# A change to a kernel

A Trainium2 kernel in Tile. Each change is traced through the code before it is run; then its result is given, and at the end why.

## The inputs

From the reference program:

~~~python
D_MODEL = 1024
BATCH = 1
SEQ = 512
DEPTH = 2
HEAD_DIM = 64
A_HEADS = 8
B_HEADS = 4
DILATED_CONFIGS = ((128, 1), (512, 4), (2048, 16))
MAX_WINDOW = 2048
Q_BLOCK = 128
A_WIDTH = A_HEADS * HEAD_DIM
B_QK_WIDTH = B_HEADS * 2 * HEAD_DIM
B_V_WIDTH = B_HEADS * 2 * HEAD_DIM
ATTN_IN = 3 * A_WIDTH + 2 * B_QK_WIDTH + B_V_WIDTH
ATTN_OUT = A_WIDTH + B_V_WIDTH
ATTN_SPLITS = (A_WIDTH, 2 * A_WIDTH, 3 * A_WIDTH, 3 * A_WIDTH + B_QK_WIDTH, 3 * A_WIDTH + 2 * B_QK_WIDTH)
LRU_WIDTH = D_MODEL
LRU_BLOCKS = 8
LRU_BLOCK_WIDTH = LRU_WIDTH // LRU_BLOCKS
LRU_C = 8.0
REC_CONV = 4
FFN_DIM = 3 * D_MODEL
FFN_CONV = 3
N_EVEN = (DEPTH + 1) // 2
N_ODD = DEPTH // 2
NORM_EPS = 1e-6
NEG_INF = -1e30
kernel_name = "hybrid_dilated_diff_rglru_convffn"
~~~

The reference program's inputs, by name, type and shape:

~~~text
x: float32 [1, 512, 1024]
attn_norm: float32 [1, 1024]
attn_w_in: float32 [1, 1024, 3072]
attn_w_out: float32 [1, 1024, 1024]
a_q_norm: float32 [1, 64]
a_k_norm: float32 [1, 64]
b_q_norm: float32 [1, 64]
b_k_norm: float32 [1, 64]
b_sub_norm: float32 [1, 128]
b_lam_q1: float32 [1, 64]
b_lam_k1: float32 [1, 64]
b_lam_q2: float32 [1, 64]
b_lam_k2: float32 [1, 64]
rec_norm: float32 [1, 1024]
rec_w_in: float32 [1, 1024, 2048]
rec_conv_w: float32 [1, 4, 1024]
rec_conv_b: float32 [1, 1024]
rec_gate_a_w: float32 [1, 8, 128, 128]
rec_gate_a_b: float32 [1, 1024]
rec_gate_x_w: float32 [1, 8, 128, 128]
rec_gate_x_b: float32 [1, 1024]
rec_a_param: float32 [1, 1024]
rec_w_out: float32 [1, 1024, 1024]
ffn_norm: float32 [2, 1024]
ffn_w_up: float32 [2, 1024, 6144]
ffn_conv_w: float32 [2, 3, 6144]
ffn_conv_b: float32 [2, 6144]
ffn_w_down: float32 [2, 3072, 1024]
~~~

## The kernel

This version passes the check below.

~~~python
import math
from contextlib import ExitStack
from functools import partial
import numpy as np
import concourse.bass as bass
import concourse.tile as tile
from concourse import mybir
from concourse.masks import make_identity
from concourse._compat import with_exitstack
F32 = mybir.dt.float32
F32R = mybir.dt.float32r
AF = mybir.ActivationFunctionType
ALU = mybir.AluOpType
AX = mybir.AxisListType
PSUM = bass.MemoryType.PSUM
P = 128
S = 512
D = 1024
KC = D // P
NB = S // P
FF = 3072
NJ = FF // P
HD = 64
NT = 8
ORDER = (4, 5, 6, 7, 0, 1, 2, 3)
BATCHES = ((0, 1), (2,), (3,))
PLACES = dict(qk=9, sc=(12, 14, 16), tr=(18.5, 20.7, 23.5, 25.2), step=1, out=27.3, norm=29)
LAST = dict(qk=7.5, sc=(9.8, 10.5, 11.2), tr=(12.7, 13.4, 14.2, 15), step=0.35, out=16.2, norm=18)
OUT_GROUP = 0.65
TOK = 17
EARLY = 4
V_BUFS = 3
WARM = 8
EPS = 1e-6
LAM_INIT = 0.8 - 0.6 * math.exp(-0.3 * 0)
SLOPES = [float(np.float32(2.0 ** (-8.0 * (h + 1) / 12))) for h in range(12)]
C_ATTN_G = 0
C_FFN_G = (8, 16)
C_REC_G = 24
C_AQ, C_AK, C_BQ, C_BK, C_BS = 32, 33, 34, 35, 36
C_RCW = 37
C_RCB = 69
C_GAB = 77
C_GXB = 85
C_AP = 93
C_FCW = (101, 293)
C_FCB = (245, 437)
NPAR = 485
@with_exitstack
def trunk(
    ctx: ExitStack,
    tc: tile.TileContext,
    xT: bass.AP,
    par: bass.AP,
    lamv: bass.AP,
    dist: bass.AP,
    w_att: bass.AP,
    w_ao: bass.AP,
    w_up: bass.AP,
    w_dn: bass.AP,
    w_ri: bass.AP,
    w_rg: bass.AP,
    w_ro: bass.AP,
    outT: bass.AP,
):
    nc = tc.nc
    V, A, T, G = nc.vector, nc.scalar, nc.tensor, nc.gpsimd
    const = ctx.enter_context(tc.tile_pool(name="const", bufs=1))
    rawp = ctx.enter_context(tc.tile_pool(name="rawp", bufs=4))
    whp = ctx.enter_context(tc.tile_pool(name="whp", bufs=4))
    wlp = ctx.enter_context(tc.tile_pool(name="wlp", bufs=4))
    xp = ctx.enter_context(tc.tile_pool(name="xp", bufs=1))
    actp = ctx.enter_context(tc.tile_pool(name="actp", bufs=1))
    mm = ctx.enter_context(tc.tile_pool(name="mm", bufs=4, space=PSUM))
    pa = ctx.enter_context(tc.tile_pool(name="pa", bufs=4, space=PSUM))
    uid = [0]
    def nm(s):
        uid[0] += 1
        return f"{s}{uid[0]}"
    def bank(s):
        return pa.tile([P, S], F32, tag="pa", name=nm(s))
    def split(src, n=1024):
        hi = whp.tile([P, n], F32R, tag="wh", name=nm("wh"))
        A.copy(hi, src)
        lo = wlp.tile([P, n], F32R, tag="wl", name=nm("wl"))
        V.tensor_tensor(lo, src, hi.bitcast(F32), ALU.subtract)
        return hi, lo
    def load(ap, n=1024, parts=1):
        raw = rawp.tile([P, n], F32, tag="raw", name=nm("raw"))
        for i in range(parts):
            c = slice(i * n // parts, (i + 1) * n // parts)
            nc.sync.dma_start(raw[:, c], ap[:, c])
        return raw
    def wunit(ap, n=1024):
        return split(load(ap, n), n)
    def mm3(out, wh, wl, xh, xl, first, last, order=lambda ins: ins):
        order(T.matmul(out, wh, xh, start=first, stop=False))
        order(T.matmul(out, wh, xl, start=False, stop=False))
        return order(T.matmul(out, wl, xh, start=False, stop=last))
    def mean_rows(name, hi, x, lo):
        A.copy(hi, x)
        V.tensor_tensor(lo, x, hi.bitcast(F32), ALU.subtract)
        ps = bank(name)
        return ps, lambda order: (order(T.matmul(ps, ones_r, hi, start=True, stop=False)),
                                  order(T.matmul(ps, ones_r, lo, start=False, stop=True)))
    todo = []
    ready = []
    AHEAD = 2
    def prefetch(n):
        while todo and len(ready) < n:
            ready.append(wunit(*todo.pop(0)))
    def next_unit():
        prefetch(AHEAD + 1)
        return ready.pop(0)
    last_mm = [None]
    def job(xs, order=range(KC)):
        wh, wl = next_unit()
        ps = mm.tile([P, S], F32, tag="mm", name=nm("mm"))
        for i, k in enumerate(order):
            c = slice(k * P, (k + 1) * P)
            last_mm[0] = mm3(ps, wh[:, c], wl[:, c], xs[k][0], xs[k][1], i == 0, i == KC - 1)
        return ps
    A.preload_act_table_set("natural_log_exp_and_others")
    pt = const.tile([P, NPAR], F32, name="pt")
    A.dma_start(pt[:, :KC], par[:, :KC])
    ident = const.tile([P, P], F32, name="ident")
    make_identity(nc, ident)
    oneb = const.tile([P, 1], F32, name="oneb")
    V.memset(oneb, 1.0 / P)
    ones_r = const.tile([P, P], F32R, name="ones_r")
    V.tensor_copy(ones_r, oneb.to_broadcast([P, P]))
    ones = const.tile([P, P], F32, name="ones")
    V.memset(ones, 1.0 / P)
    epsb = const.tile([P, 1], F32, name="epsb")
    V.memset(epsb, EPS)
    tinyb = const.tile([P, 1], F32, name="tinyb")
    V.memset(tinyb, 1e-30)
    def col(c, n=1):
        return pt[:, c : c + n]
    def rsqrt_small(pool, v, n):
        y = pool.tile([P, n], F32, tag="rsy", name=nm("rsy"))
        A.activation(y, v, AF.Ln)
        A.activation(y, y, AF.Exp, scale=-0.5)
        t = pool.tile([P, n], F32, tag="rst", name=nm("rst"))
        V.tensor_tensor(t, y, y, ALU.mult)
        V.tensor_tensor(t, t, v, ALU.mult)
        V.tensor_scalar(t, t, -0.5, 1.5, ALU.mult, ALU.add)
        V.tensor_tensor(y, y, t, ALU.mult)
        return y
    def softplus_setup():
        sp = const.tile([P, KC], F32, name="sp")
        e = const.tile([P, KC], F32, name="sp_e")
        z = const.tile([P, KC], F32, name="sp_z")
        z2 = const.tile([P, KC], F32, name="sp_z2")
        pa = col(C_AP, KC)
        V.tensor_scalar(z, pa, -1.0, None, ALU.mult)
        V.tensor_tensor(e, pa, z, ALU.max)
        A.activation(e, e, AF.Exp, scale=-1.0)
        V.tensor_scalar(sp, z, 0.0, None, ALU.max)
        V.tensor_scalar(z2, e, 2.0, None, ALU.add)
        V.reciprocal(z2, z2)
        V.tensor_tensor(z, e, z2, ALU.mult)
        V.tensor_tensor(z2, z, z, ALU.mult)
        V.tensor_scalar(e, z2, 2.0 / 17, 2.0 / 15, ALU.mult, ALU.add)
        for n in (13, 11, 9, 7, 5, 3, 1):
            V.tensor_tensor(e, e, z2, ALU.mult)
            V.tensor_scalar(e, e, 2.0 / n, None, ALU.add)
        V.tensor_tensor(e, e, z, ALU.mult)
        V.tensor_tensor(sp, sp, e, ALU.add)
        sp8 = const.tile([P, KC], F32, name="sp8")
        V.tensor_scalar(sp8, sp, 8.0, None, ALU.mult)
        spm8 = const.tile([P, KC], F32, name="spm8")
        V.tensor_scalar(spm8, sp, -8.0, None, ALU.mult)
        return sp8, spm8
    lru = []
    with ExitStack() as actx:
        ap1 = actx.enter_context(tc.tile_pool(name="ap1", bufs=1))
        ap2 = actx.enter_context(tc.tile_pool(name="ap2", bufs=2))
        smp = actx.enter_context(tc.tile_pool(name="smp", bufs=2))
        tiny = actx.enter_context(tc.tile_pool(name="tiny", bufs=4))
        xs = []
        x_acc = [None]
        def x_split(raw, cs):
            for c in cs:
                src = raw[:, (c % 2) * S : (c % 2 + 1) * S]
                hi = xp.tile([P, S], F32R, tag=f"xh{c}", name=nm("xh"))
                last = A.activation(hi, src, AF.Copy, scale=col(C_ATTN_G + c))
                lo = xp.tile([P, S], F32R, tag=f"xl{c}", name=nm("xl"))
                V.scalar_tensor_tensor(lo, src, col(C_ATTN_G + c), hi.bitcast(F32), ALU.mult, ALU.subtract)
                xs.append((hi, lo))
            return last
        def x_square(raw, cs):
            for c in cs:
                sq = smp.tile([P, S], F32, tag="sq", name=nm("xsq"))
                A.activation(sq, raw[:, (c % 2) * S : (c % 2 + 1) * S], AF.Square)
                if c == 0:
                    x_acc[0] = sq
                else:
                    acc = smp.tile([P, S], F32, tag="sm3", name=nm("xacc"))
                    V.tensor_tensor(acc, x_acc[0], sq, ALU.add)
                    x_acc[0] = acc
        dist_a = ap1.tile([P, S], F32, tag="da", name="dist_a")
        dist_b = ap1.tile([P, S], F32, tag="db", name="dist_b")
        lnc = ap1.tile([P, S], F32, tag="lnc", name="lnc")
        rstd = const.tile([P, NB], F32, name="rstd")
        eterm = const.tile([P, NB], F32, name="eterm")
        gq = const.tile([P, 4], F32, name="gq")
        lam = const.tile([P, 1], F32, name="lam")
        def small_setup():
            nc.sync.dma_start(dist_a, dist[0])
            nc.sync.dma_start(lnc, dist[1])
            nc.sync.dma_start(dist_b, dist[2])
            lv = smp.tile([P, 4 * HD], F32, tag="sq", name="lv")
            nc.sync.dma_start(lv, lamv)
            lp = smp.tile([P, 2, HD], F32, tag="sq", name="lp")
            V.tensor_tensor(lp[:, 0], lv[:, 0:HD], lv[:, HD : 2 * HD], ALU.mult)
            V.tensor_tensor(lp[:, 1], lv[:, 2 * HD : 3 * HD], lv[:, 3 * HD :], ALU.mult)
            ls = ap1.tile([P, 2], F32, tag="ls", name="ls")
            V.tensor_reduce(ls, lp, axis=AX.X, op=ALU.add)
            A.activation(ls, ls, AF.Exp)
            V.tensor_tensor(lam, ls[:, 1:2], ls[:, 0:1], ALU.subtract)
            V.tensor_scalar(lam, lam, LAM_INIT, None, ALU.subtract)
        def q_gains():
            V.tensor_scalar(gq[:, 0:1], col(C_AQ), HD ** -0.5, None, ALU.mult)
            V.tensor_copy(gq[:, 1:2], col(C_AK))
            V.tensor_scalar(gq[:, 2:3], col(C_BQ), HD ** -0.5, None, ALU.mult)
            V.tensor_copy(gq[:, 3:4], col(C_BK))
        def token_stats(acc):
            ps = bank("tok")
            for b in range(NB):
                pe(T.matmul(ps[:, b : b + 1], acc[:, b * P : (b + 1) * P], ones[:, :1], start=True, stop=True))
            ssq = tiny.tile([P, NB], F32, tag="ssq", name="ssq")
            V.tensor_scalar(ssq, ps[:, :NB], P / D, EPS, ALU.mult, ALU.add)
            y = rsqrt_small(tiny, ssq, NB)
            V.tensor_copy(rstd, y)
            V.tensor_scalar(eterm, ssq, EPS, None, ALU.mult)
        CW = 3 * P
        setup_mark = [None]
        tiles = [{} for _ in ORDER]
        def pe(ins):
            return tc.keep_in_program_order(ins)
        def first_tile():
            xr = [ap2.tile([P, 13 * P], F32, tag=("pth", "ptl")[u % 2], name=nm("xr"))[:, : 2 * S] for u in range(4)]
            wr = [rawp.tile([P, 2 * CW], F32, tag="raw", name=nm("raw")) for u in range(4)]
            for u in range(4):
                for j in range(2 if u == 0 else 1):
                    cx, cw = (slice(j * S, (j + 1) * S), slice(j * CW, (j + 1) * CW)) if u == 0 else (slice(None),) * 2
                    nc.sync.dma_start(xr[u][:, cx], xT[u][:, cx])
                    nc.sync.dma_start(wr[u][:, cw], w_att[ORDER[0], u][:, cw])
            nc.sync.dma_start(pt[:, KC:], par[:, KC:])
            units = []
            for u in range(4):
                if u:
                    x_split(xr[u], (2 * u, 2 * u + 1))
                    units.append(split(wr[u], 2 * CW))
                    with tc.issue_after(last.ins):
                        x_square(xr[u - 1], (2 * u - 2, 2 * u - 1))
                    continue
                wh = whp.tile([P, 2 * CW], F32R, tag="wh", name=nm("wh"))
                wl = wlp.tile([P, 2 * CW], F32R, tag="wl", name=nm("wl"))
                for j in range(2):
                    cw = slice(j * CW, (j + 1) * CW)
                    last = x_split(xr[0], (j,))
                    with tc.issue_after(last.ins):
                        last = A.copy(wh[:, cw], wr[0][:, cw])
                    V.tensor_tensor(wl[:, cw], wr[0][:, cw], wh[:, cw].bitcast(F32), ALU.subtract)
                units.append((wh, wl))
            x_square(xr[3], (6, 7))
            return units
        def group(n, u, b):
            t = tiles[n]
            if b == 0:
                if u == 0:
                    t["banks"] = [mm.tile([P, S], F32, tag="mm", name=nm("pj")) for _ in range(NB)]
                if n == 0:
                    if u == 0:
                        t["units"] = first_tile()
                    t["w"] = t["units"][u]
                    prefetch(min(u, 2))
                else:
                    t["w"] = next_unit()
            wh, wl = t["w"]
            tb = slice(b * P, (b + 1) * P)
            o = t["banks"][b][:, :CW]
            for j in range(2):
                k = 2 * u + j
                cw = slice(j * CW, (j + 1) * CW)
                pe(T.matmul(o, xs[k][0][:, tb], wh[:, cw], start=k == 0, stop=False))
                pe(T.matmul(o, xs[k][1][:, tb], wh[:, cw], start=False, stop=False))
                pe(T.matmul(o, xs[k][0][:, tb], wl[:, cw], start=False, stop=k == KC - 1))
            if u == 3:
                with tc.high_priority():
                    evacuate(n, b)
                    if n:
                        scale_v(n, b, t["banks"][b][:, 2 * P : CW])
        def evacuate(n, b):
            t = tiles[n]
            if b == 0:
                t["raw"] = ap2.tile([P, NB, 2, P], F32, tag="raw", name=nm("qkraw"))
                t["v"] = ap2.tile([P, NB, 2 * P], F32R, tag="v", name=nm("v"), bufs=V_BUFS)
                if n == 0:
                    t["vraw"] = smp.tile([P, S], F32, tag="t", name=nm("vraw"), bufs=1)
            pj = t["banks"][b]
            A.copy(t["raw"][:, b].rearrange("p i e -> p (i e)"), pj[:, : 2 * P])
            if n == 0:
                A.copy(t["vraw"][:, b * P : (b + 1) * P], pj[:, 2 * P : CW])
        def scale_v(n, b, v):
            t = tiles[n]
            v4 = t["v"][:, b].rearrange("p (x y e) -> p x y e", x=2, y=2)
            vh, vl = (v4[:, :, 0], v4[:, :, 1]) if ORDER[n] < 4 else (v4[:, 0], v4[:, 1])
            r = rstd[:, b : b + 1]
            vv = v.rearrange("p (s e) -> p s e", s=2)
            A.activation(vh, vv, AF.Copy, scale=r)
            setup_mark[0] = V.scalar_tensor_tensor(vl, vv, r, vh.bitcast(F32), ALU.mult, ALU.subtract)
        def first_stats():
            token_stats(x_acc[0])
            for b in range(NB):
                scale_v(0, b, tiles[0]["vraw"][:, b * P : (b + 1) * P])
        def qk_square(n, half):
            raw = tiles[n]["raw"]
            if half == 0:
                tiles[n]["ms"] = tiny.tile([P, NB, 4], F32, tag="ms", name=nm("ms"))
            bs = slice(2 * half, 2 * half + 2)
            tag, bufs = ("o", 1) if n < 6 else ("sq", 2)
            sq = smp.tile([P, 2, 2 * P], F32, tag=tag, name=nm("sq"), bufs=bufs)
            A.activation(sq.rearrange("p b e -> p (b e)"), raw[:, bs].rearrange("p b i e -> p (b i e)"), AF.Square)
            V.tensor_reduce(tiles[n]["ms"][:, bs], sq.rearrange("p b (g e) -> p b g e", g=4), axis=AX.X, op=ALU.add)
        def qk_norm(n):
            raw, ms = tiles[n]["raw"], tiles[n]["ms"]
            V.scalar_tensor_tensor(ms, ms, 1.0 / HD, eterm.unsqueeze(2).to_broadcast([P, NB, 4]), ALU.mult, ALU.add)
            f = rsqrt_small(tiny, ms.rearrange("p b g -> p (b g)"), 4 * NB)
            for half in range(2):
                rv = raw[:, 2 * half : 2 * half + 2].rearrange("p b i (h e) -> p (b i h) e", h=2)
                V.tensor_tensor(rv, rv, f[:, 8 * half : 8 * half + 8].unsqueeze(2).to_broadcast([P, 8, HD]), ALU.mult)
        def qk_transpose(n):
            raw = tiles[n]["raw"]
            res = tiles[n]["qk"] = []
            for i in range(2):
                ps = bank("qkt")
                for b in range(NB):
                    pe(T.transpose(ps[:, b * P : (b + 1) * P], raw[:, b, i], ident))
                g = gq[:, (0 if ORDER[n] < 4 else 2) + i :][:, 0:1]
                hi = ap2.tile([P, S], F32R, tag=f"qh{i}", name=nm("qh"))
                A.activation(hi, ps, AF.Copy, scale=g)
                lo = ap2.tile([P, S], F32R, tag=f"ql{i}", name=nm("ql"))
                V.scalar_tensor_tensor(lo, ps, g, hi.bitcast(F32), ALU.mult, ALU.subtract)
                res.append((hi, lo))
        oT = {}
        def where(n):
            return LAST if n == NT - 1 else PLACES
        def head_bias(h):
            bt = ap2.tile([P, S], F32, tag="bias", name=nm("bias"))
            if h < 8:
                V.scalar_tensor_tensor(bt, dist_a, -SLOPES[h], lnc, ALU.mult, ALU.add)
            else:
                V.tensor_scalar(bt, dist_b, -SLOPES[h], None, ALU.mult)
            return bt
        def products(qk, blocks):
            (qh, ql), (kh, kl) = qk
            banks = (bank("S"), bank("S"))
            res, at = {}, 0
            for i in blocks:
                n = (i + 1) * P
                qs = slice(i * P, (i + 1) * P)
                for j, (q, k) in enumerate(((qh, kh), (ql, kh), (qh, kl))):
                    for s in range(2):
                        hs = slice(s * HD, (s + 1) * HD)
                        pe(T.matmul(banks[s][:, at : at + n], q[hs, qs], k[hs, :n], start=j == 0, stop=j == 2))
                for s in range(2):
                    res[s, i] = banks[s][:, at : at + n]
                at += n
            return res
        def softmax_row(ps, i, bt):
            n = (i + 1) * P
            e = smp.tile([P, n], F32, tag=f"sm{i}", name=nm("sm"))
            mx = tiny.tile([P, 1], F32, tag="mx", name=nm("mx"))
            V.tensor_tensor_reduce(out=e[:, :n], in0=ps, in1=bt[:, S - n :], scale=-1.0, scalar=3e38,
                                   op0=ALU.add, op1=ALU.min, accum_out=mx)
            sm = tiny.tile([P, 1], F32, tag="sum", name=nm("sum"))
            A.activation(e[:, :n], e[:, :n], AF.Exp, scale=-1.0, bias=mx, accum_out=sm)
            V.reciprocal(sm, sm)
            return e, sm
        def transposed(e, i, pth, ptl):
            ps = bank("pt")
            for b in range(i + 1):
                pe(T.transpose(ps[:, b * P : (b + 1) * P], e[:, b * P : (b + 1) * P], ident))
            src = ps[:, : (i + 1) * P].rearrange("p (b q) -> p b q", q=P)
            sl = slice(i, i + 3 * i + 1, 3)
            A.copy(pth[:, sl], src)
            V.tensor_tensor(ptl[:, sl], src, pth[:, sl].bitcast(F32), ALU.subtract)
        def pv(out, v, pth, ptl, s=None):
            for b in range(NB):
                ph = pth[:, 4 * b : 3 * b + NB].rearrange("p b q -> p (b q)")
                pl = ptl[:, 4 * b : 3 * b + NB].rearrange("p b q -> p (b q)")
                q = slice(b * P, S)
                first, last = b == 0, b == NB - 1
                if s is None:
                    pe(T.matmul(out[:, q], v[:, b, :P], ph, start=first, stop=False))
                    pe(T.matmul(out[:, q], v[:, b, :P], pl, start=False, stop=False))
                    pe(T.matmul(out[:, q], v[:, b, P:], ph, start=False, stop=last))
                else:
                    c = s * P
                    if not first:
                        pe(T.matmul(out[:HD, q], v[:, b, c : c + HD], pl, start=False, stop=False))
                    pe(T.matmul(out[:, q], v[:, b, c : c + P], ph, start=first, stop=last))
                    if first:
                        pe(T.matmul(out[:HD, q], v[:, b, c : c + HD], pl, start=False, stop=False))
        def pt_tiles():
            return (ap2.tile([P, 13, P], F32R, tag="pth", name=nm("pth")),
                    ap2.tile([P, 13, P], F32R, tag="ptl", name=nm("ptl")))
        def o_tiles(p):
            hi = actp.tile([P, S], F32R, tag=f"ah{p}", name=nm("oh"))
            lo = actp.tile([P, S], F32R, tag=f"al{p}", name=nm("ol"))
            oT[p] = (hi, lo)
            return hi, lo
        def attn_a(n):
            p = ORDER[n]
            st = {}
            def sc(blocks):
                if blocks[0] == 0:
                    st["b"] = [head_bias(2 * p + s) for s in range(2)]
                rows = products(tiles[n]["qk"], blocks)
                for i in blocks:
                    for s in range(2):
                        e, r = softmax_row(rows[s, i], i, st["b"][s])
                        A.activation(e, e, AF.Copy, scale=r)
                        st["e", s, i] = e
            def tr(s, i):
                if i == 0:
                    st["pt", s] = pt_tiles()
                transposed(st["e", s, i], i, *st["pt", s])
            def out(s):
                ps = bank("O")
                pv(ps, tiles[n]["v"], *st["pt", s], s)
                if s == 0:
                    st["o"] = smp.tile([P, S], F32, tag="o", name=nm("o"), bufs=1)
                    st["t"] = smp.tile([P, S], F32, tag="t", name=nm("t"), bufs=1)
                lo_half, own = ((ps[HD:], slice(0, HD)), (ps[:HD], slice(HD, P)))[s]
                A.copy(st["t"][own], lo_half)
                V.tensor_tensor(st["o"][own], ps[own], st["t"][own], ALU.add)
                if s == 1:
                    hi, lo = o_tiles(p)
                    A.copy(hi, st["o"])
                    V.tensor_tensor(lo, st["o"], hi.bitcast(F32), ALU.subtract)
            at = where(n)
            steps = [(g, partial(sc, b)) for g, b in zip(at["sc"], BATCHES)]
            steps += [(g + s * at["step"], partial(tr, s, i)) for i, g in enumerate(at["tr"]) for s in range(2)]
            return steps + [(at["out"] + s * at["step"], partial(out, s)) for s in range(2)]
        def attn_b(n):
            p = ORDER[n]
            st = {}
            def sc(blocks):
                if blocks[0] == 0:
                    st["b"] = head_bias(4 + p)
                rows = products(tiles[n]["qk"], blocks)
                for i in blocks:
                    for c in range(2):
                        st[i, c] = softmax_row(rows[c, i], i, st["b"])
                        if c == 0:
                            e0, r0 = st[i, 0]
                            A.activation(e0, e0, AF.Copy, scale=r0)
                        else:
                            (e0, _), (e1, r1) = st[i, 0], st[i, 1]
                            V.tensor_tensor(r1, r1, lam, ALU.mult)
                            V.scalar_tensor_tensor(e0, e1, r1, e0, ALU.mult, ALU.add)
            def tr(i):
                if i == 0:
                    st["pt"] = pt_tiles()
                transposed(st[i, 0][0], i, *st["pt"])
            def out():
                o_ps = bank("O")
                pv(o_ps, tiles[n]["v"], *st["pt"])
                st["o"] = smp.tile([P, S], F32, tag="sq", name=nm("ob"))
                A.copy(st["o"], o_ps)
                sq = smp.tile([P, S], F32, tag="sm3", name=nm("obsq"))
                A.activation(sq, o_ps, AF.Square)
                hi = smp.tile([P, S], F32R, tag="sq", name=nm("obh"))
                lo = smp.tile([P, S], F32R, tag="t", name=nm("obl"), bufs=1)
                st["ms"] = mean_rows("obms", hi, sq, lo)
            def norm():
                o = st["o"]
                ps, products_of = st["ms"]
                products_of(pe)
                y = smp.tile([P, S], F32, tag="sm3", name=nm("oby"))
                A.activation(y, ps, AF.Ln, bias=epsb)
                A.activation(y, y, AF.Exp, scale=-0.5)
                t = smp.tile([P, S], F32, tag="sq", name=nm("obt"))
                V.tensor_tensor(t, y, y, ALU.mult)
                V.scalar_tensor_tensor(t, ps, EPS, t, ALU.add, ALU.mult)
                V.tensor_scalar(t, t, -0.5 * (1.0 - LAM_INIT), 1.5 * (1.0 - LAM_INIT), ALU.mult, ALU.add)
                V.tensor_tensor(y, y, t, ALU.mult)
                V.scalar_tensor_tensor(o, o, col(C_BS), y, ALU.mult, ALU.mult)
                hi, lo = o_tiles(p)
                A.copy(hi, o)
                V.tensor_tensor(lo, o, hi.bitcast(F32), ALU.subtract)
            at = where(n)
            steps = [(g, partial(sc, b)) for g, b in zip(at["sc"], BATCHES)]
            steps += [(g, partial(tr, i)) for i, g in enumerate(at["tr"])]
            return steps + [(at["out"], out), (at["norm"], norm)]
        early = []
        def early_out(m, k0, k1):
            if k0 == 0:
                early.append((mm.tile([P, S], F32, tag="mm", name=nm("mm")), next_unit()))
            ps, (wh, wl) = early[m]
            for i in range(k0, k1):
                k = ORDER[i]
                c = slice(k * P, (k + 1) * P)
                mm3(ps, wh[:, c], wl[:, c], *oT[k], i == 0, i == NT - 1, pe)
        warm = bank("warm")
        for _ in range(WARM):
            pe(T.matmul(warm[:, :P], ones, ones, start=True, stop=True))
        todo.extend((w_att[p, u], 2 * CW) for p in ORDER[1:] for u in range(4))
        todo.extend((w_ao[m],) for m in range(KC))
        line = [partial(group, n, u, b) for n in range(NT) for u in range(4) for b in range(NB)]
        line += [partial(early_out, m, k, k + 1) for m in range(EARLY) for k in range(NT - 2)]
        line += [partial(early_out, m, NT - 2, NT - 1) for m in range(EARLY)]
        at = {}
        here = np.cumsum([0.0] + [1.0] * (16 * NT) + [OUT_GROUP] * (len(line) - 16 * NT))
        def place(g, f):
            at.setdefault(int(np.searchsorted(here, g, side="right")) - 1, []).append((g, f))
        def urgent(f, *args):
            with tc.high_priority():
                f(*args)
        def setup():
            with tc.issue_after(setup_mark[0].ins):
                q_gains()
                small_setup()
                lru.extend(softplus_setup())
        place(TOK, partial(urgent, first_stats))
        place(TOK + 1, setup)
        for n in range(NT):
            end = 16 * n + 15
            place(end - 2, partial(urgent, qk_square, n, 0))
            place(end, partial(urgent, qk_square, n, 1))
            place(end + 0.1 if n else TOK + 0.1, partial(urgent, qk_norm, n))
            place(end + where(n)["qk"], partial(qk_transpose, n))
            for g, f in (attn_a if ORDER[n] < 4 else attn_b)(n):
                place(end + g, f)
        for g in range(max(len(line), max(at) + 1)):
            if g < len(line):
                line[g]()
            for _, f in sorted(at.get(g, ()), key=lambda e: e[0]):
                f()
    gen = ctx.enter_context(tc.tile_pool(name="gen", bufs=1))
    tmp = ctx.enter_context(tc.tile_pool(name="tmp", bufs=2))
    h = [gen.tile([P, S], F32, tag=f"h{c}", name=f"h{c}") for c in range(KC)]
    state = {}
    def norm_chunk(c, gcol):
        hi = xp.tile([P, S], F32R, tag=f"xh{c}", name=nm("xh"))
        A.activation(hi, h[c], AF.Copy, scale=col(gcol + c))
        lo = xp.tile([P, S], F32R, tag=f"xl{c}", name=nm("xl"))
        V.scalar_tensor_tensor(lo, h[c], col(gcol + c), hi.bitcast(F32), ALU.mult, ALU.subtract)
        if c == 0:
            state["xs"] = []
            state["acc"] = tmp.tile([P, S], F32, tag="acc", name=nm("acc"), bufs=1)
            A.activation(state["acc"], h[c], AF.Square)
        else:
            sq = tmp.tile([P, S], F32, tag="sq", name=nm("sq"), bufs=2)
            state["sq"] = A.activation(sq, h[c], AF.Square)
            V.tensor_tensor(state["acc"], state["acc"], sq, ALU.add)
        state["xs"].append((hi, lo))
    def norm_finish():
        with tc.issue_after(state["sq"].ins):
            A.preload_act_table_set("natural_log_exp_and_others")
        acc = state["acc"]
        hi = tmp.tile([P, S], F32R, tag="sq", name=nm("nh"), bufs=2)
        lo = tmp.tile([P, S], F32R, tag="sq", name=nm("nl"), bufs=2)
        ps, products_of = mean_rows("nrm", hi, acc, lo)
        products_of(lambda ins: ins)
        y = tmp.tile([P, S], F32, tag="rs", name=nm("rs"), bufs=1)
        A.activation(y, ps, AF.Ln, scale=P / D, bias=epsb)
        A.activation(y, y, AF.Exp, scale=-0.5)
        v = tmp.tile([P, S], F32, tag="sq", name=nm("rv"), bufs=2)
        V.tensor_scalar(v, ps, P / D, EPS, ALU.mult, ALU.add)
        t = tmp.tile([P, S], F32, tag="sq", name=nm("rt"), bufs=2)
        V.tensor_tensor(t, y, y, ALU.mult)
        V.tensor_tensor(t, t, v, ALU.mult)
        V.tensor_scalar(t, t, -0.5, 1.5, ALU.mult, ALU.add)
        V.tensor_tensor(y, y, t, ALU.mult)
        state["rs"] = y
        return state["xs"]
    def conv(ps, taps, wcol, stride, bcol, width):
        u = tmp.tile([P, S], F32, tag="us", name=nm("us"), bufs=3)
        V.tensor_tensor(u, ps, state["rs"], ALU.mult)
        c = tmp.tile([P, S], F32, tag="cv", name=nm("cv"), bufs=4)
        A.activation(c, u, AF.Identity, scale=col(wcol + (taps - 1) * stride), bias=col(bcol))
        for d in range(1, taps):
            V.scalar_tensor_tensor(c[:, d:], u[:, : S - d], col(wcol + (taps - 1 - d) * stride), c[:, d:],
                                   ALU.mult, ALU.add)
        return c
    def ffn(l, nxt, last):
        xs = state["xs"]
        def up(grp):
            acts = []
            for q in range(8):
                j = grp * 8 + q
                ug = job(xs)
                if grp == 0 and q == 0:
                    norm_finish()
                cg = conv(ug, 3, C_FCW[l] + j, 48, C_FCB[l] + j, 48)
                A.activation(cg, cg, AF.Gelu_apprx_tanh)
                uv = job(xs)
                cv = conv(uv, 3, C_FCW[l] + NJ + j, 48, C_FCB[l] + NJ + j, 48)
                V.tensor_tensor(cg, cg, cv, ALU.mult)
                pool, t = (gen, "g") if grp == 1 else (actp, "a")
                hi = pool.tile([P, S], F32R, tag=f"{t}h{q}", name=nm("fh"))
                A.copy(hi, cg)
                lo = pool.tile([P, S], F32R, tag=f"{t}l{q}", name=nm("fl"))
                V.tensor_tensor(lo, cg, hi.bitcast(F32), ALU.subtract)
                acts.append((hi, lo))
            return acts
        def down(grp, acts):
            for m in range(KC):
                ps = job(acts)
                for t in (slice(0, S // 2), slice(S // 2, S)) if last and grp == 2 and m == KC - 1 else (slice(0, S),):
                    V.tensor_tensor(h[m][:, t], ps[:, t], h[m][:, t], ALU.add)
                    if last and grp == 2:
                        (A if t.start else nc.sync).dma_start(outT[m * P : (m + 1) * P, t], h[m][:, t])
                if grp == 2 and not last:
                    norm_chunk(m, nxt)
        a0 = up(0)
        a1 = up(1)
        down(0, a0)
        a2 = up(2)
        down(1, a1)
        down(2, a2)
    def out_proj(xs, resid, nxt, order=range(KC), begun=()):
        for m in range(KC):
            if m < len(begun):
                ps, (wh, wl) = begun[m]
                k = order[-1]
                c = slice(k * P, (k + 1) * P)
                mm3(ps, wh[:, c], wl[:, c], *xs[k], False, True)
            else:
                ps = job(xs, order)
            V.tensor_tensor(h[m], ps, resid(m), ALU.add)
            norm_chunk(m, nxt)
    xr_t = {}
    def x_resid(m):
        if m % 2 == 0:
            xr_t[0] = load(xT[m // 2])
        return xr_t[0][:, (m % 2) * S : (m % 2 + 1) * S]
    def ffn_units(l):
        for u, g in ((0, None), (1, 0), (2, 1), (None, 2)):
            if u is not None:
                todo.extend((w_up[l, 16 * u + q],) for q in range(16))
            if g is not None:
                todo.extend((w_dn[l, g, m],) for m in range(KC))
    ffn_units(0)
    todo.extend((w_ri[n],) for n in range(2 * KC))
    todo.extend((w_ro[m],) for m in range(KC))
    ffn_units(1)
    out_proj(oT, x_resid, C_FFN_G[0], ORDER, early)
    ffn(0, C_REC_G, False)
    sp8, spm8 = lru
    xs = state["xs"]
    def gate_unit(g):
        raw = load(w_rg[g])
        res = []
        for b in range(2):
            src = raw[:, b * S : (b + 1) * S]
            hi = actp.tile([P, S], F32R, tag=f"ah{4 * b + 2 * g}", name=nm("gwh"))
            A.copy(hi, src)
            lo = actp.tile([P, S], F32R, tag=f"ah{4 * b + 2 * g + 1}", name=nm("gwl"))
            V.tensor_tensor(lo, src, hi.bitcast(F32), ALU.subtract)
            res.append((hi, lo))
        return res
    gw = [gate_unit(0), gate_unit(1)]
    rr, tt, uu, gg = {}, {}, {}, {}
    mark = [None]
    def after(f):
        with ExitStack() as st:
            if mark[0] is not None:
                st.enter_context(tc.issue_after(mark[0].ins))
            mark[0] = f()
    def lru_in(n):
        ps = job(xs)
        if n == 0:
            norm_finish()
        xr = conv(ps, 4, C_RCW + n, 8, C_RCB + n, 8)
        xh = tmp.tile([P, S], F32R, tag="xrh", name=nm("xrh"), bufs=3)
        A.copy(xh, xr)
        xl = tmp.tile([P, S], F32R, tag="xrl", name=nm("xrl"), bufs=3)
        V.tensor_tensor(xl, xr, xh.bitcast(F32), ALU.subtract)
        return xr, xh, xl
    def lru_gates(n, xr, xh, xl):
        c = slice(n % 4 * P, (n % 4 + 1) * P)
        pr = bank("pr")
        pi = bank("pi")
        with tc.issue_after(last_mm[0].ins):
            for ps, g in ((pr, gw[0]), (pi, gw[1])):
                mm3(ps, g[n // 4][0][:, c], g[n // 4][1][:, c], xh, xl, True, True)
        r = rr[n] = gen.tile([P, S], F32, tag=f"gl{n}", name=nm("r"))
        u = uu[n] = actp.tile([P, S], F32, tag=f"al{n}", name=nm("u"))
        t = tt[n] = gen.tile([P, S], F32, tag=f"gh{n}", name=nm("t"))
        def act():
            A.activation(r, pr, AF.Sigmoid, bias=col(C_GAB + n))
            A.activation(u, pi, AF.Sigmoid, bias=col(C_GXB + n))
            return A.activation(t, r, AF.Tanh, scale=sp8[:, n : n + 1])
        after(act)
        V.tensor_tensor(u, u, xr, ALU.mult)
    def lru_decay(ns):
        def decay():
            for n in ns:
                last = A.activation(rr[n], rr[n], AF.Exp, scale=spm8[:, n : n + 1])
                a2 = tmp.tile([P, S], F32, tag="sq", name=nm("a2"), bufs=2)
                A.activation(a2, rr[n], AF.Square)
                V.scalar_tensor_tensor(tt[n], a2, 1.0, tt[n], ALU.add, ALU.mult)
            return last
        def root():
            for n in ns:
                last = A.activation(tt[n], tt[n], AF.Sqrt, bias=tinyb)
            return last
        after(decay)
        after(root)
    def lru_scan(n):
        V.tensor_tensor(uu[n], uu[n], tt[n], ALU.mult)
        V.tensor_tensor_scan(uu[n], rr[n], uu[n], 0.0, ALU.mult, ALU.add)
    def gate_in(n):
        ps = job(xs)
        g = gg[n] = actp.tile([P, S], F32, tag=f"ah{n}", name=nm("gate"))
        V.tensor_tensor(g, ps, state["rs"], ALU.mult)
    ins = []
    for n in range(KC):
        ins.append(lru_in(n))
        if n > 1:
            lru_gates(n - 2, *ins[n - 2])
        if n == KC // 2 + 1:
            lru_decay(range(KC // 2))
        if n > KC // 2 + 1:
            lru_scan(n - KC // 2 - 2)
    for n in range(2):
        gate_in(n)
        lru_gates(KC - 2 + n, *ins[KC - 2 + n])
        lru_scan(KC // 2 - 2 + n)
    lru_decay(range(KC // 2, KC))
    for n in range(2, KC):
        gate_in(n)
        if n < 6:
            lru_scan(KC // 2 + n - 2)
    hg = []
    def gelu():
        for n in range(KC):
            last = A.activation(gg[n], gg[n], AF.Gelu_apprx_tanh)
            V.tensor_tensor(uu[n], uu[n], gg[n], ALU.mult)
            hi = gen.tile([P, S], F32R, tag=f"gh{n}", name=nm("gh"))
            A.copy(hi, uu[n])
            lo = gen.tile([P, S], F32R, tag=f"gl{n}", name=nm("gl"))
            V.tensor_tensor(lo, uu[n], hi.bitcast(F32), ALU.subtract)
            hg.append((hi, lo))
        return last
    after(gelu)
    out_proj(hg, lambda m: h[m], C_FFN_G[1])
    ffn(1, None, True)
def _dist():
    d = np.arange(P)[:, None] + (S - P) - np.arange(S)[None, :]
    c = ((d >= 0) & (d <= 128)).astype(np.int64) + ((d >= 0) & (d % 4 == 0)) + ((d >= 0) & (d % 16 == 0))
    da = np.where(c > 0, d, 1e32)
    lc = np.where(c > 0, np.log(np.maximum(c, 1)), 0.0)
    db = np.where(d >= 0, d, 1e32)
    return np.stack([da, lc, db]).astype(np.float32)
def _chunks(v):
    return np.asarray(v).reshape(-1, P).T
def _layout(i):
    x = np.asarray(i["x"])[0]
    par = np.concatenate(
        [_chunks(i["attn_norm"]), _chunks(i["ffn_norm"]), _chunks(i["rec_norm"])]
        + [np.tile(np.asarray(i[k])[0], 2)[:, None] for k in ("a_q_norm", "a_k_norm", "b_q_norm", "b_k_norm")]
        + [_chunks(i["b_sub_norm"]), _chunks(i["rec_conv_w"]), _chunks(i["rec_conv_b"]),
           _chunks(i["rec_gate_a_b"]), _chunks(i["rec_gate_x_b"]), _chunks(i["rec_a_param"])]
        + [c for l in range(2) for c in (_chunks(i["ffn_conv_w"][l]), _chunks(i["ffn_conv_b"][l]))],
        axis=1)
    assert par.shape == (P, NPAR)
    lamv = np.broadcast_to(
        np.concatenate([np.asarray(i[k])[0] for k in ("b_lam_q1", "b_lam_k1", "b_lam_q2", "b_lam_k2")]),
        (P, 4 * HD))
    w = np.asarray(i["attn_w_in"])[0].reshape(4, 2, P, 6, 4, P)
    w = w.reshape(4, 2, P, 2, 3, 4, P).transpose(3, 5, 0, 2, 1, 4, 6)
    w_att = w.reshape(NT, 4, P, 2 * 3 * P)
    def m_tiles(w):
        w = np.asarray(w)
        n = w.shape[1] // P
        return w.reshape(KC, P, n, P).transpose(2, 1, 0, 3).reshape(n, P, KC * P)
    up = np.stack([m_tiles(i["ffn_w_up"][l]).reshape(2, NJ, P, KC * P).transpose(1, 0, 2, 3).reshape(2 * NJ, P, -1)
                   for l in range(2)])
    dn = np.stack([np.stack([m_tiles(np.asarray(i["ffn_w_down"][l])[g * D : (g + 1) * D]) for g in range(3)])
                   for l in range(2)])
    ri = m_tiles(i["rec_w_in"][0])
    ri = np.concatenate([ri[KC:], ri[:KC]])
    rg = np.stack([np.asarray(i[k])[0].transpose(1, 0, 2).reshape(P, -1) for k in ("rec_gate_a_w", "rec_gate_x_w")])
    xT = x.T.reshape(4, 2, P, S).transpose(0, 2, 1, 3).reshape(4, P, 2 * S)
    return dict(xT=xT, par=par, lamv=lamv, dist=_dist(), w_att=w_att, w_ao=m_tiles(i["attn_w_out"][0]),
                w_up=up, w_dn=dn, w_ri=ri, w_rg=rg, w_ro=m_tiles(i["rec_w_out"][0]))
def kernel(**inputs):
    import concourse.bacc as _bacc
    import concourse.tile as _tile
    from concourse import mybir as _mybir
    from concourse.bass_utils import run_bass_kernel_spmd as _run
    nc = _bacc.Bacc("TRN2", target_bir_lowering=False, num_devices=1)
    arrays, args = {}, []
    for name, a in _layout(inputs).items():
        a = np.ascontiguousarray(a)
        arrays[f"in_{name}_dram"] = a
        args.append(nc.dram_tensor(f"in_{name}_dram", a.shape, _mybir.dt.from_np(a.dtype), kind="ExternalInput").ap())
    out = nc.dram_tensor("out_dram", (D, S), _mybir.dt.float32, kind="ExternalOutput").ap()
    with _tile.TileContext(nc) as tc:
        trunk(tc, *args, out)
    r = _run(nc, [arrays], core_ids=[0])
    return np.ascontiguousarray(r.results[0]["out_dram"].T)[None]
~~~

## The check

Each version is built for the chip and then run in the instruction-level simulator with its race detector on. The run must end, and the outputs must be finite and agree with the reference within bounds. A version can fail by a data race, a semaphore race, a deadlock, NaN or inf, wrong values, a read of memory that it has not written, or a refusal by the build. The simulator fills memory that was never written with NaN and refuses most reads of bytes that still belong to an earlier tile. Tile gives a tile its slot at its first write; tiles of one tag take their slots in the order in which the code first writes them, while other ready work may be reordered; a deadlock over slots is found when the kernel is built.

## Change 1, to the kernel above

~~~diff
--- before.py
+++ after.py
@@ -22,7 +22,7 @@
 NJ = FF // P
 HD = 64
 NT = 8
-ORDER = (4, 5, 6, 7, 0, 1, 2, 3)
+ORDER = (4, 0, 5, 1, 6, 2, 7, 3)
 BATCHES = ((0, 1), (2,), (3,))
 PLACES = dict(qk=9, sc=(12, 14, 16), tr=(18.5, 20.7, 23.5, 25.2), step=1, out=27.3, norm=29)
 LAST = dict(qk=7.5, sc=(9.8, 10.5, 11.2), tr=(12.7, 13.4, 14.2, 15), step=0.35, out=16.2, norm=18)
@@ -321,7 +321,7 @@
             if half == 0:
                 tiles[n]["ms"] = tiny.tile([P, NB, 4], F32, tag="ms", name=nm("ms"))
             bs = slice(2 * half, 2 * half + 2)
-            tag, bufs = ("o", 1) if n < 6 else ("sq", 2)
+            tag, bufs = ("o", 1) if n < 2 or ORDER[n - 2] >= 4 else ("sq", 2)
             sq = smp.tile([P, 2, 2 * P], F32, tag=tag, name=nm("sq"), bufs=bufs)
             A.activation(sq.rearrange("p b e -> p (b e)"), raw[:, bs].rearrange("p b i e -> p (b i e)"), AF.Square)
             V.tensor_reduce(tiles[n]["ms"][:, bs], sq.rearrange("p b (g e) -> p b g e", g=4), axis=AX.X, op=ALU.add)
~~~

### Trace

1. The diff, hunk by hunk.
 - `ORDER` becomes (4,0,5,1,6,2,7,3). The `attn_b` tiles are now n = 0,2,4,6 and the `attn_a` tiles n = 1,3,5,7. This touches the weight order, `oT` keys, and tags o, t, sq, sm3, bias, pth and ptl.
 - `qk_square` takes tag `o` (1 buffer) for n = 0,1,2,4,6, and `sq` (2 buffers) for n = 3,5,7.

2. Weights and keys. `todo` walks `ORDER[1:]`, and `group` pulls units in the same order. `early_out` reads `oT[ORDER[i]]`. At i = 5 the tile is n = 5 (a), whose `out(1)` is placed at 95+28.3 = 123.3, before line index 128. At i = 6 the tile is n = 6 (b), with norm at 111+29 = 140. The first line with k = 6 is index 152, at position 128+24·0.65 = 143.6, which is later. All keys exist. `out_proj` takes `order[-1]` = 3, which is n = 7. This closes.

3. Does tag `o` lock? `attn_a(1)` writes it at 58.3 and finishes at 59.3. The squares of n = 3 at 61 and 63 use `sq`, and those of n = 4 at 77 and 79 use `o`, after that tile's last reader in the code. For n = 6, the squares at 109 and 111 follow `attn_a(3)` at 90.3 and 91.3, and precede `attn_a(5)` at 122.3. Each square is read by its own `tensor_reduce`. No cycle.

4. Does tag `sq` lock? For `attn_b(2)`, `ob` and `obh` are written at 74.3 and `obt` at norm 76. The squares of n = 3 are at 61 and 63, those of n = 5 at 93 and 95, and those of n = 7 at 125 and 127, while `attn_b(6)` writes at 138.3. `obt` takes the slot of `obh`, whose last reader is the norm matmul before it. This closes.

5. pth and ptl, 2 buffers. A b tile uses one of each, an a tile two. `attn_b(6)` holds one until `out` at 138.3. `attn_a(7)` needs its first at 127+12.7 = 139.7 and its second at 140.05. Both come after 138.3, so slots are free.

6. Tag `t`, 1 buffer. `obl` of n = 6 lives from 138.3 to 140. `attn_a(7)` writes `t` at 127+16.2 = 143.2. This closes.

7. Tag `sm3`, 2 buffers, first and middle trips. `attn_b(0)` writes two e tiles at 31, `tr(3)` reads e0 at 40.2, `obsq` comes at 42.3 and `oby` at 44. `attn_a(1)` writes two at 47, read at 56.2 and 57.2. `attn_b(2)` writes at 63, transposes at 72.2, and writes `obsq` at 74.3. No overlap.

8. Tag `sm3`, last trip. Tile 7 uses `LAST`, and tile 6 is now a b tile under `PLACES`. Placements:
 - 127: `attn_b(6)` row 3, two tiles; e1 ends there, e0 at `tr(3)` 136.2.
 - 138.2 (127+11.2): `attn_a(7)` row 3, `e = smp.tile(... tag=f"sm{i}")` for s = 0 and s = 1, two tiles.
 - 138.3 (111+27.3): `attn_b(6)` `out`, `sq = smp.tile(... tag="sm3", name=nm("obsq"))`.
 - 140 (111+29): `norm`, `products_of(pe)`.
 - 142 and 142.35: `tr(0,3)` and `tr(1,3)` of tile 7.

 `sorted(... key=e[0])` and the monotone `searchsorted` keep 138.2 ahead of 138.3 whatever the index.

9. Can `obsq` get a slot? Tiles of one tag are first written in code order, so both e tiles of tile 7 come first and hold both slots. Each is rescaled in place by `A.activation(e, e, AF.Copy, scale=r)`, and its last reader is `pe(T.transpose(... e[:, ...]))` at 142 or later. The mean matmuls at 140 read `hi` and `lo`, made from `obsq` by `A.copy(hi, x)` and the subtract. They go through `pe`, that is `tc.keep_in_program_order`, as do the transposes, so the transposes stand behind them.

 The cycle: `obsq` waits for the release of e(0,3); that release waits for the transpose at 142; the transpose waits for the norm matmul at 140; the matmul waits for `hi`, hence for `obsq`. Nothing breaks it.

10. Does the old order avoid this? There tile 6 was p = 2, an a tile, whose `out` takes only o and t, and the b tiles all had the wide `PLACES` spacing. The cycle therefore comes from the new neighbour pair 6 and 7.

11. Weighing. Steps 2 to 7 close. Step 8's placement with step 9's cycle depends on no timing: three `sm3` tiles are needed before a fixed-order transpose can free one of two slots. The forecast is a slot deadlock, found when the kernel is built, before any value is computed.

Verdict before the run: it deadlocks (chance of passing: 4 in 100).

### Result

The version deadlocked.

~~~text
DeadlockException: Deadlock detected!
Tile wh616_2795 (needed by I-2796, InstTensorCopy from kernel.py::84) is waiting for a slot of tag 'wh' of pool 'whp' (bufs=4); all of that tag's slots are held by wh538_2465, wh570_2601, wh597_2710, wh605_2746.
Tile raw697_3129 (needed by I-3130, InstDMACopy from kernel.py::92) is waiting for a slot of tag 'raw' of pool 'rawp' (bufs=4); all of that tag's slots are held by raw615_2793, raw661_2943, raw683_3085, raw690_3108.
Tile obsq653_2923 (needed by I-2924, InstActivation from kernel.py::476) is waiting for a slot of tag 'sm3' of pool 'smp' (bufs=2); all of that tag's slots are held by sm645_2894, sm648_2901.
If the tiles on a line above must be live at the same time, raise bufs= for their tag or give some of them another tag.
  line 806, in kernel: with _tile.TileContext(nc) as tc:
~~~

## Trying a fix

Steps 8 and 9 found it: obsq653_2923 waits for tag 'sm3' (bufs=2), held by sm645_2894 and sm648_2901, tile 7's row-3 tiles. The 'wh' and 'raw' lines are likely downstream. Row 3 at 138.2 must move past tile 6's norm at 140.

~~~diff
--- before.py
+++ after.py
@@ -26,5 +26,5 @@
 BATCHES = ((0, 1), (2,), (3,))
 PLACES = dict(qk=9, sc=(12, 14, 16), tr=(18.5, 20.7, 23.5, 25.2), step=1, out=27.3, norm=29)
-LAST = dict(qk=7.5, sc=(9.8, 10.5, 11.2), tr=(12.7, 13.4, 14.2, 15), step=0.35, out=16.2, norm=18)
+LAST = dict(qk=7.5, sc=(9.8, 10.5, 13.1), tr=(12.7, 13.4, 14.2, 15), step=0.35, out=16.2, norm=18)
 OUT_GROUP = 0.65
 TOK = 17
~~~

Row 3 of tile 7 now stands at 140.1, after obsq at 138.3 and oby at 140, and before its transposes at 142 and 142.35. Both norm tiles are released without any later transpose, so two sm3 slots suffice. Space is unchanged. The two S banks are taken later among the four of tag pa, but their readers need no later TensorE work. A second slot cycle elsewhere is the remaining risk, and looks small. Chance of passing: 90 in 100.

The patched version passed the check.

The run confirms that moving row 3 to 140.1 closes the fault with bufs and both hunks kept; the patched version was not run on a chip. The patch cures it, giving up only row 3's earlier place. One word is false: that row 3 "must move past tile 6's norm". A tag of its own for `obsq` would also break the circle in the code, though no run tested it.

## Why change 1 failed

The deciding rule comes from the check's description and the code: tiles of one tag are first written in code order, and `pe` fixes the order of the TensorE work. A tile may therefore not wait for a slot whose release stands behind its own consumers. In the kernel before the change the last `attn_b` tile is n = 3, with `norm` at 92, before row 3 of n = 4 at 95.

On a chip. The build stops while the instructions are being ordered, so no program exists and nothing reaches a chip.

The trace in hindsight. The forecast of a deadlock was right. Steps 8 and 9 decided it: the placements 138.2, 138.3, 140 and 142 recount correctly, and the patched version, which changes only the first of them, passed. One side claim is false. Step 10 says that the old tile 6 is one "whose `out` takes only o and t"; that `out` also takes `bank("O")` and, at s == 1, the `ah` and `al` tiles of `o_tiles`. None of these is `sm3`, so its conclusion stands. The message shows no wait on tags `o`, `sq`, `t`, `pth` or `ptl`, which agrees with steps 3 to 6. The trace did not predict the `wh` and `raw` waits, which are gone in the patched version.

To carry over. When a reorder or a changed placement alters which steps of two neighbouring tiles interleave, list by placement every first write of each shared tag across the two. Then check that the holders' last readers do not stand behind the waiting tile's consumers in a fixed engine order.
